# A change to a kernel

A Trainium2 kernel in Tile. Each change is traced through the code before it is run; then its result is given, and at the end why.

## The inputs

From the reference program:

~~~python
D_MODEL = 1024
BATCH = 1
SEQ = 256
DEPTH = 2
DEC_BATCH = 1
DEC_SEQ = 64
PAST_LEN = 256
CHUNK = 64
N_MIXERS = 2
N_CONV_LAYERS = (DEPTH + N_MIXERS - 1) // N_MIXERS
N_ATTN_LAYERS = DEPTH // N_MIXERS
CONV_WIDTH = 3
N_HEADS = 16
HEAD_DIM = D_MODEL // N_HEADS
D_FF = 2816
Q_BLOCK = 128
FFN_RESIDUAL = 0.5
NORM_EPS = 1e-6
FORGET_BIAS_MEAN = 3.0
NEG_INF = -1e30
kernel_name = "conv_fox_macaron_stream_step"
_drawn_inputs = setup_inputs
def setup_inputs(seed: int = 0) -> dict:
    key = jax.random.key(seed)
    ks = jax.random.split(key, 18)
    nrm = lambda k, shape: jax.random.normal(k, shape, jnp.float32)
    D, H, F = D_MODEL, N_HEADS, D_FF
    return {
        "x_prompt": nrm(ks[0], (BATCH, SEQ, D)),
        "x_sample": nrm(ks[1], (DEC_BATCH, DEC_SEQ, D)),
        "state_conv": nrm(ks[2], (N_CONV_LAYERS, DEC_BATCH, CONV_WIDTH - 1, D)),
        "cache_k": nrm(ks[3], (N_ATTN_LAYERS, DEC_BATCH, PAST_LEN, H, HEAD_DIM)),
        "cache_v": nrm(ks[4], (N_ATTN_LAYERS, DEC_BATCH, PAST_LEN, H, HEAD_DIM)),
        "cache_logf": jax.nn.log_sigmoid(FORGET_BIAS_MEAN + 0.5 * nrm(ks[5], (N_ATTN_LAYERS, DEC_BATCH, PAST_LEN, H))),
        "norm_ffn": 1.0 + 0.05 * nrm(ks[6], (DEPTH, 2, D)),
        "ffn_w_in": nrm(ks[7], (DEPTH, 2, D, 2 * F)) * D ** -0.5,
        "ffn_w_out": nrm(ks[8], (DEPTH, 2, F, D)) * F ** -0.5,
        "norm_mix": 1.0 + 0.05 * nrm(ks[9], (DEPTH, D)),
        "conv_w_in": nrm(ks[10], (N_CONV_LAYERS, D, 3 * D)) * D ** -0.5,
        "conv_w": nrm(ks[11], (N_CONV_LAYERS, CONV_WIDTH, D)) * CONV_WIDTH ** -0.5,
        "conv_w_out": nrm(ks[12], (N_CONV_LAYERS, D, D)) * D ** -0.5,
        "attn_w_in": nrm(ks[13], (N_ATTN_LAYERS, D, 3 * D + H)) * D ** -0.5,
        "attn_b_f": FORGET_BIAS_MEAN + 0.5 * nrm(ks[14], (N_ATTN_LAYERS, H)),
        "q_norm": 1.0 + 0.05 * nrm(ks[15], (N_ATTN_LAYERS, HEAD_DIM)),
        "k_norm": 1.0 + 0.05 * nrm(ks[16], (N_ATTN_LAYERS, HEAD_DIM)),
        "attn_w_out": nrm(ks[17], (N_ATTN_LAYERS, D, D)) * D ** -0.5,
    }
def setup_inputs(seed=0):
    import zlib
    import numpy as np
    out = dict(_drawn_inputs(seed))
    spreads = {}
    factors = {'cache_logf': 8.0, 'q_norm': 6.966}
    for name, (base, spread) in spreads.items():
        noise = np.random.default_rng([zlib.crc32(name.encode()), seed]).standard_normal(out[name].shape)
        drawn = base * np.exp(spread * noise) if base else spread * noise
        out[name] = __import__('jax').numpy.asarray(drawn.astype(out[name].dtype))
    for name, factor in factors.items():
        out[name] = (out[name] * factor).astype(out[name].dtype)
    return out
~~~

## The kernel

This version passes the check below.

~~~python
from contextlib import ExitStack
import concourse.bass as bass
import concourse.tile as tile
from concourse import mybir
from concourse.masks import make_identity
from concourse._compat import with_exitstack
F32 = mybir.dt.float32
F32R = mybir.dt.float32r
I32 = mybir.dt.int32
BF16 = mybir.dt.bfloat16
AF = mybir.ActivationFunctionType
ALU = mybir.AluOpType
AX = mybir.AxisListType
PSUM = bass.MemoryType.PSUM
P = 128
D = 1024
KD = D // P
S = 256
TS = 64
T = S + TS
PAST = 256
H = 16
HD = 64
FF = 2816
KF = FF // P
CW = 256
KC = 8
NK = S + PAST + TS
NEG = -1e30
EPS = 1e-6
SEGS = ((0, S), (S, TS))
PRE = 4
LAT = dict(rstd=2.5, raw=1, norm=12, evac=4.5, soft=4.5, pt=1, vr=2, next=1.5)
TOKT = ((0, P), (P, P), (2 * P, TS))
TOKF = (0, P, T - P)
TOKA = tuple((t0, P) for t0 in TOKF)
WARM = (30, 14, 8)
PIECES = ((0, 2), (2, 5), (5, 8))
@with_exitstack
def trunk_kernel(
    ctx: ExitStack,
    tc: tile.TileContext,
    x_prompt, x_sample, state_conv, cache_k, cache_v, cache_logf,
    norm_ffn, ffn_w_in, ffn_w_out, norm_mix,
    conv_w_in, conv_w, conv_w_out,
    attn_w_in, attn_b_f, q_norm, k_norm, attn_w_out,
    y_prompt, y_sample, cs_prompt, cs_sample,
    k_prompt, v_prompt, f_prompt, k_sample, v_sample, f_sample,
):
    nc = tc.nc
    TT = nc.vector.tensor_tensor
    TSC = nc.vector.tensor_scalar
    STT = nc.vector.scalar_tensor_tensor
    const = ctx.enter_context(tc.tile_pool(name="const", bufs=1))
    wraw = ctx.enter_context(tc.tile_pool(name="wraw", bufs=3))
    whi = ctx.enter_context(tc.tile_pool(name="whi", bufs=3))
    wlo = ctx.enter_context(tc.tile_pool(name="wlo", bufs=3))
    tmp = ctx.enter_context(tc.tile_pool(name="tmp", bufs=2))
    ps_mm = ctx.enter_context(tc.tile_pool(name="ps_mm", bufs=4, space=PSUM))
    ps_aux = ctx.enter_context(tc.tile_pool(name="ps_aux", bufs=4, space=PSUM))
    def aux(name):
        return ps_aux.tile([P, 512], F32, tag="aux", name=name)
    def slab(wd, k0, nk, c0, cw=CW):
        return wd.rearrange("(k p) c -> p k c", p=P)[:, k0:k0 + nk, c0:c0 + cw]
    jobs = []
    def ffn_jobs(i, f):
        for jj in range(FF // CW):
            jobs.append((slab(ffn_w_in[i, f], 0, KC, jj * CW), KC, CW))
            jobs.append((slab(ffn_w_in[i, f], 0, KC, FF + jj * CW), KC, CW))
        for mp in range(D // CW):
            for k0 in range(0, KF, KC):
                nk = min(KC, KF - k0)
                jobs.append((slab(ffn_w_out[i, f], k0, nk, mp * CW), nk, CW))
    ffn_jobs(0, 0)
    for pp in range(D // CW):
        for part in (1, 2, 0):
            jobs.append((slab(conv_w_in[0], 0, KC, part * D + pp * CW), KC, CW))
    for mp in range(D // CW):
        jobs.append((slab(conv_w_out[0], 0, KC, mp * CW), KC, CW))
    ffn_jobs(0, 1)
    ffn_jobs(1, 0)
    jobs.append((slab(attn_w_in[0], 0, KC, 3 * D, H), KC, H))
    for pp in range(D // CW):
        for part in range(3):
            jobs.append((slab(attn_w_in[0], 0, KC, part * D + pp * CW), KC, CW))
    for mp in range(D // CW):
        jobs.append((slab(attn_w_out[0], 0, KC, mp * CW), KC, CW))
    ffn_jobs(1, 1)
    job_at = [0]
    loaded = [None]
    def open_slab():
        j = job_at[0]
        job_at[0] += 1
        src, nk, cw = jobs[j]
        raw = wraw.tile([P, KC, CW], F32, tag="wr", name=f"wr{j}")
        hi = whi.tile([P, KC, CW], F32R, tag="wh", name=f"wh{j}")
        lo = wlo.tile([P, KC, CW], F32R, tag="wl", name=f"wl{j}")
        r, h, l = raw[:, :nk, :cw], hi[:, :nk, :cw], lo[:, :nk, :cw]
        def load(ks):
            loaded[0] = nc.sync.dma_start(out=r[:, ks], in_=src[:, ks]).ins
        def high(ks, on_vector=False):
            if on_vector:
                nc.vector.tensor_copy(h[:, ks], r[:, ks])
            else:
                nc.scalar.copy(out=h[:, ks], in_=r[:, ks])
        def low(ks):
            TT(out=l[:, ks], in0=r[:, ks], in1=h[:, ks].bitcast(F32), op=ALU.subtract)
        return (hi, lo), nk, load, (high, low)
    ready = []
    def next_slab():
        if ready:
            return ready.pop(0)
        w, nk, load, split = open_slab()
        for k0 in range(0, nk, nk // 2):
            ks = slice(k0, k0 + nk // 2)
            load(ks)
            for part in split:
                part(ks)
        return w
    def mm3(ps, w, c0, m, kk, xh, xl, first, last):
        wh = w[0][:, kk, c0:c0 + m]
        wl = w[1][:, kk, c0:c0 + m]
        nc.tensor.matmul(ps, lhsT=wh, rhs=xh, start=first, stop=False)
        nc.tensor.matmul(ps, lhsT=wh, rhs=xl, start=False, stop=False)
        nc.tensor.matmul(ps, lhsT=wl, rhs=xh, start=False, stop=last)
    wones = const.tile([P, P], BF16, name="wones")
    nc.vector.memset(wones, 1.0)
    ident = const.tile([P, P], F32, name="ident")
    make_identity(nc, ident)
    made = nc.cur_bb.bb.instructions[-1]
    ones = const.tile([P, 1], F32, name="ones")
    nc.gpsimd.memset(ones, 1.0)
    init = tc.tile_pool(name="init", bufs=1)
    ipool = init.__enter__()
    veca = ipool.tile([32, P], F32, name="veca")
    vecb = ipool.tile([56, P], F32, name="vecb")
    xin = ipool.tile([P, 3, D], F32, name="xin")
    p0 = slice(0, PIECES[0][1] * P)
    rest = slice(PIECES[0][1] * P, D)
    nc.scalar.dma_start(out=veca, in_=norm_ffn.rearrange("a b (k p) -> (a b k) p", p=P))
    nc.scalar.dma_start(out=xin[0:TS, 2, p0], in_=x_sample[0, :, p0])
    nc.scalar.dma_start(out=xin[0:TS, 2, rest], in_=x_sample[0, :, rest])
    first = [open_slab() for _ in range(2)]
    for k0, k1 in PIECES:
        cc = slice(k0 * P, k1 * P)
        nc.sync.dma_start(out=xin[:, 0:2, cc], in_=x_prompt[0].rearrange("(c p) f -> p c f", p=P)[:, :, cc])
        first[0][2](slice(k0, k1))
    for k0 in (0, KC // 2):
        first[1][2](slice(k0, k0 + KC // 2))
    with tc.issue_after(loaded[0]):
        nc.sync.dma_start(out=vecb[0:16], in_=norm_mix.rearrange("a (k p) -> (a k) p", p=P))
        nc.sync.dma_start(out=vecb[16:40], in_=conv_w[0].rearrange("a (k p) -> (a k) p", p=P))
        nc.sync.dma_start(out=vecb[40:56], in_=state_conv[0, 0].rearrange("a (k p) -> (a k) p", p=P))
    act0 = const.tile([P, 1], F32, name="act0")
    nc.scalar.activation(act0, ones, AF.Silu)
    vecT = const.tile([P, 88], F32, name="vecT")
    def vectors(v, n, o):
        vps = aux("vps")
        nc.tensor.transpose(vps[:, 0:n], v, ident[:n, :n])
        nc.vector.tensor_copy(vecT[:, o:o + n], vps[:, 0:n])
    def g_ffn(i, f):
        return lambda k: vecT[:, (2 * i + f) * KD + k:(2 * i + f) * KD + k + 1]
    def g_mix(i):
        return lambda k: vecT[:, 32 + i * KD + k:32 + i * KD + k + 1]
    xT = const.tile([P, KD, T], F32, name="xT")
    xh = const.tile([P, KD, T], F32R, name="xh")
    xl = const.tile([P, KD, T], F32R, name="xl")
    state = {}
    def norm_tile(k, gain):
        g = gain(k)
        TSC(xh[:, k], xT[:, k], g, None, ALU.mult)
        STT(xl[:, k], xT[:, k], g, xh[:, k].bitcast(F32), ALU.mult, ALU.subtract)
        if k == 0:
            sqa = tmp.tile([P, T], F32, tag="sqa", name="sqa", bufs=1)
            state["sqa"] = sqa
            nc.scalar.activation(sqa, xT[:, k], AF.Square)
        else:
            sq = tmp.tile([P, T], F32, tag="sq", name="sq")
            nc.scalar.activation(sq, xT[:, k], AF.Square)
            TT(out=state["sqa"], in0=state["sqa"], in1=sq, op=ALU.add)
    def rsqrt_cols(y, t, m):
        TSC(y.bitcast(I32), m.bitcast(I32), -0.5, float(0x5F3759DF), ALU.mult, ALU.add)
        for _ in range(3):
            TT(out=t, in0=y, in1=y, op=ALU.mult)
            STT(t, t, -0.5, m, ALU.mult, ALU.mult)
            STT(y, t, 1.5, y, ALU.add, ALU.mult)
    def token_rstd(name):
        return spread_rstd(frame_rstd(name), name)
    def frame_rstd(name, ss=None):
        with tc.high_priority():
            if ss is None:
                ss = aux(f"ss_{name}")
                for c, t0 in enumerate(TOKF):
                    nc.tensor.matmul(ss[:, c:c + 1], lhsT=state["sqa"][:, t0:t0 + P], rhs=ones, start=True, stop=True)
            m = tmp.tile([P, 3], F32, tag="rm", name=f"m_{name}")
            t = tmp.tile([P, 3], F32, tag="rt", name=f"t_{name}")
            rt = tmp.tile([P, 3], F32, tag="rstdT", name=f"rT_{name}")
            TSC(m, ss[:, 0:3], 1.0 / D, EPS, ALU.mult, ALU.add)
            rsqrt_cols(rt, t, m)
        return rt
    def spread_rstd(rt, name, tiles=TOKA):
        with tc.high_priority():
            rp = aux(f"rp_{name}")
            for c, (t0, tn) in enumerate(tiles):
                nc.tensor.transpose(rp[:, t0:t0 + tn], rt[:tn, c:c + 1].to_broadcast([tn, P]), ident[:tn, :tn])
            R = tmp.tile([P, T], F32, tag="rstd", name=f"R_{name}", bufs=1)
            nc.vector.tensor_copy(R, rp[:, :T])
        return R
    xg = g_ffn(0, 0)
    head = [ps_mm.tile([P, 512], F32, tag="mm", name=f"head{m}") for m in range(2)]
    xss = const.tile([P, 3], F32, name="xss")
    nc.gpsimd.memset(xss, 1.0)
    xps = {}
    def transpose_in(k0, k1):
        for k in range(k0, k1):
            xps[k] = ps_mm.tile([P, 512], F32, tag="mm", name=f"xps{k}") if k % 4 == 3 else aux(f"xps{k}")
            for c, (t0, tn) in enumerate(TOKT):
                nc.tensor.transpose(xps[k][:, t0:t0 + tn], xin[:tn, c, k * P:(k + 1) * P], ident[:tn, :tn])
    def take_hi(k0, k1):
        for k in range(k0, k1):
            nc.scalar.activation(xh[:, k], xps[k][:, :T], AF.Copy, scale=xg(k))
    def take_lo(k0, k1):
        for k in range(k0, k1):
            STT(xl[:, k], xps[k][:, :T], xg(k), xh[:, k].bitcast(F32), ALU.mult, ALU.subtract)
    def keep(k0, k1):
        for k in range(k0, k1):
            nc.scalar.copy(out=xT[:, k], in_=xps[k][:, :T])
    def multiply(part, k0, k1, ms):
        for m in ms:
            w = first[m // 2][0][part == 2]
            x = xl if part == 1 else xh
            for k in range(k0, k1):
                nc.tensor.matmul(head[m][:, :T], lhsT=w[:, k, (m % 2) * P:(m % 2 + 1) * P], rhs=x[:, k],
                                 start=(part == 0 and k == 0), stop=(part == 2 and k == KD - 1))
    def warm(n):
        ps = aux("warm")
        for _ in range(n):
            nc.tensor.matmul(ps[:, 0:P], lhsT=wones, rhs=wones, start=True, stop=True)
    with tc.manual_schedule(engines={nc.tensor.engine, nc.scalar.engine, nc.vector.engine}):
        p0, p1, p2 = PIECES
        (_, _, _, split_a), (_, _, _, split_b) = first
        warm(WARM[0])
        vectors(veca, 32, 0)
        warm(WARM[1])
        transpose_in(*p0)
        take_hi(*p0)
        hi_a, lo_a = split_a
        hi_b, lo_b = split_b
        hi_a(slice(*p0), True)
        take_lo(*p0)
        lo_a(slice(*p0))
        keep(*p0)
        warm(WARM[2])
        multiply(0, *p0, (0, 1))
        multiply(1, *p0, (0, 1))
        transpose_in(*p1)
        take_hi(*p1)
        hi_a(slice(*p1))
        take_lo(*p1)
        lo_a(slice(*p1))
        keep(*p1)
        multiply(2, *p0, (0, 1))
        multiply(0, *p1, (0, 1))
        multiply(1, *p1, (0, 1))
        transpose_in(*p2)
        take_hi(*p2)
        hi_a(slice(*p2))
        take_lo(*p2)
        lo_a(slice(*p2))
        keep(*p2)
        multiply(2, *p1, (0, 1))
        for part in range(3):
            multiply(part, *p2, (0, 1))
        for c, (_, tn) in enumerate(TOKT):
            nc.scalar.activation(xin[:tn, c], xin[:tn, c], AF.Square, accum_out=xss[:tn, c:c + 1])
        halves = (slice(0, KC // 2), slice(KC // 2, KC))
        for ks in halves:
            hi_b(ks, True)
        for ks in halves:
            lo_b(ks)
        head += [ps_mm.tile([P, 512], F32, tag="mm", name=f"head{m}") for m in (2, 3)]
        multiply(0, 0, KD, (2, 3))
        multiply(1, 0, KD, (2, 3))
        rt = frame_rstd("f00", xss)
        multiply(2, 0, KD, (2,))
        state["R"] = spread_rstd(rt, "f00", TOKT)
        ready.append(next_slab())
        multiply(2, 0, KD, (3,))
        vectors(vecb, 56, 32)
    init.__exit__(None, None, None)
    lpast = const.tile([P, 2, H], F32, tag="lpast", name="lpast")
    gq = const.tile([P, 1], F32, tag="gq", name="gq")
    gk = const.tile([P, 1], F32, tag="gk", name="gk")
    bf = const.tile([P, H], F32, tag="bf", name="bf")
    small = ExitStack()
    small.enter_context(tc.issue_after(made))
    nc.gpsimd.dma_start(out=lpast, in_=cache_logf[0, 0].rearrange("(c p) h -> p c h", p=P))
    for g, src in ((gq, q_norm), (gk, k_norm)):
        for hh in range(2):
            nc.gpsimd.dma_start(out=g[hh * HD:(hh + 1) * HD], in_=src[0].rearrange("(d o) -> d o", o=1))
    nc.gpsimd.dma_start(out=bf, in_=attn_b_f.to_broadcast([P, H]))
    gkf = const.tile([P, HD], F32, tag="gkf", name="gkf")
    nc.gpsimd.dma_start(out=gkf, in_=k_norm.to_broadcast([P, HD]))
    small.close()
    mask1 = const.tile([P, 2 * P], F32, tag="mask1", name="mask1")
    nc.gpsimd.memset(mask1, 0.0)
    nc.gpsimd.affine_select(out=mask1[:, P:], in_=mask1[:, P:], compare_op=ALU.is_ge, fill=NEG,
                            base=0, pattern=[[-1, P]], channel_multiplier=1)
    masks = const.tile([P, PAST + TS], F32, tag="masks", name="masks")
    nc.gpsimd.memset(masks, 0.0)
    for hh in range(2):
        m = masks[hh * TS:(hh + 1) * TS, 0:TS]
        nc.gpsimd.affine_select(out=m, in_=m, compare_op=ALU.is_ge, fill=NEG, base=0,
                                pattern=[[-1, TS]], channel_multiplier=1)
    qa, ka = [], []
    for b in range(2):
        q = const.tile([P, 2, T], F32, tag=f"qa{b}", name=f"qa{b}")
        k = const.tile([P, 2, NK], F32, tag=f"ka{b}", name=f"ka{b}")
        for t in (q, k):
            nc.gpsimd.memset(t[0:HD, 1], 0.0)
            nc.gpsimd.memset(t[HD:P, 0], 0.0)
            nc.gpsimd.memset(t[HD:HD + 2, 0], 1.0)
            nc.gpsimd.memset(t[0:2, 1], 1.0)
        qa.append(q)
        ka.append(k)
    tri = const.tile([P, PAST + TS], F32, tag="tri", name="tri")
    nc.gpsimd.memset(tri, 1.0)
    nc.gpsimd.affine_select(out=tri, in_=tri, compare_op=ALU.is_ge, fill=0.0, base=0,
                            pattern=[[1, PAST + TS]], channel_multiplier=-1)
    tris = const.tile([P, TS], F32, tag="tris", name="tris")
    nc.gpsimd.memset(tris, 1.0)
    nc.gpsimd.affine_select(out=tris, in_=tris, compare_op=ALU.is_ge, fill=0.0, base=P - TS,
                            pattern=[[1, TS]], channel_multiplier=-1)
    nc.gpsimd.memset(tris[0:P - TS], 0.0)
    def ffn(i, f, next_gain, pool, head=None):
        gh = pool.tile([P, KF, T], F32R, tag="gh", name=f"gh{i}{f}")
        gl = pool.tile([P, KF, T], F32R, tag="gl", name=f"gl{i}{f}")
        R = None
        for jj in range(FF // CW):
            sl = []
            wa = None if head and jj == 0 else next_slab()
            for sub in range(2):
                if wa is None:
                    pa = head[sub]
                else:
                    pa = ps_mm.tile([P, 512], F32, tag="mm", name="pa")
                    for k in range(KD):
                        mm3(pa[:, :T], wa, sub * P, P, k, xh[:, k], xl[:, k], k == 0, k == KD - 1)
                if R is None:
                    R = state.pop("R") if head else token_rstd(f"f{i}{f}")
                at = tmp.tile([P, T], F32, tag="at", name="at")
                TT(out=at, in0=pa[:, :T], in1=R, op=ALU.mult)
                st = tmp.tile([P, T], F32, tag="st", name="st", bufs=3)
                nc.scalar.activation(st, at, AF.Silu)
                sl.append(st)
            wb = None if wa is None else next_slab()
            for sub in range(2):
                j = 2 * jj + sub
                if wb is None:
                    pb = head[2 + sub]
                else:
                    pb = ps_mm.tile([P, 512], F32, tag="mm", name="pb")
                    for k in range(KD):
                        mm3(pb[:, :T], wb, sub * P, P, k, xh[:, k], xl[:, k], k == 0, k == KD - 1)
                bt = tmp.tile([P, T], F32, tag="bt", name="bt")
                TT(out=bt, in0=pb[:, :T], in1=R, op=ALU.mult)
                TT(out=bt, in0=bt, in1=sl[sub], op=ALU.mult)
                nc.scalar.copy(out=gh[:, j], in_=bt)
                TT(out=gl[:, j], in0=bt, in1=gh[:, j].bitcast(F32), op=ALU.subtract)
        for mp in range(D // CW):
            po = [ps_mm.tile([P, 512], F32, tag="mm", name="po") for _ in range(2)]
            for k0 in range(0, KF, KC):
                nk = min(KC, KF - k0)
                w = next_slab()
                for sub in range(2):
                    for kk in range(nk):
                        k = k0 + kk
                        mm3(po[sub][:, :T], w, sub * P, P, kk, gh[:, k], gl[:, k], k == 0, k == KF - 1)
            for sub in range(2):
                m = 2 * mp + sub
                STT(xT[:, m], po[sub][:, :T], 0.5, xT[:, m], ALU.mult, ALU.add)
                if next_gain is not None:
                    norm_tile(m, next_gain)
                else:
                    final_out(m)
    def final_out(m):
        tp = aux("tpo")
        for c, (t0, tn) in enumerate(TOKT):
            nc.tensor.transpose(tp[:tn, c * P:(c + 1) * P], xT[:, m, t0:t0 + tn], ident)
        yo = tmp.tile([P, 3, P], F32, tag="yo", name="yo")
        nc.scalar.copy(out=yo[:, 0:2], in_=tp[:, 0:2 * P].rearrange("p (c f) -> p c f", f=P))
        nc.vector.tensor_copy(yo[:TS, 2], tp[:TS, 2 * P:3 * P])
        fs = slice(m * P, (m + 1) * P)
        nc.sync.dma_start(out=y_prompt[0].rearrange("(c p) f -> p c f", p=P)[:, :, fs], in_=yo[:, 0:2])
        nc.scalar.dma_start(out=y_sample[0, :, fs], in_=yo[:TS, 2])
    def out_proj(yh, yl, next_gain):
        for mp in range(D // CW):
            w = next_slab()
            po = [ps_mm.tile([P, 512], F32, tag="mm", name="pm") for _ in range(2)]
            for ks in ((range(KD - 1), range(KD - 1, KD)) if mp == 0 else (range(KD),)):
                for sub in range(2):
                    for k in ks:
                        mm3(po[sub][:, :T], w, sub * P, P, k, yh[:, k], yl[:, k], k == 0, k == KD - 1)
            for sub in range(2):
                m = 2 * mp + sub
                TT(out=xT[:, m], in0=po[sub][:, :T], in1=xT[:, m], op=ALU.add)
                norm_tile(m, next_gain)
    def conv_mixer(next_gain, pool):
        yh = pool.tile([P, KD, T], F32R, tag="yh", name="cyh")
        yl = pool.tile([P, KD, T], F32R, tag="yl", name="cyl")
        us = pool.tile([P, KD, 4], F32, tag="us", name="us")
        UO = (2, S + 4)
        W = T + 4
        R = R2 = None
        for pp in range(D // CW):
            ct, ut, cv = [], [], []
            for part in range(3):
                w = next_slab()
                for sub in range(2):
                    j = 2 * pp + sub
                    pc = ps_mm.tile([P, 512], F32, tag="mm", name="pc")
                    for k in range(KD):
                        mm3(pc[:, :T], w, sub * P, P, k, xh[:, k], xl[:, k], k == 0, k == KD - 1)
                    if R is None:
                        R = token_rstd("c")
                        R2 = tmp.tile([P, T], F32, tag="r2", name="r2", bufs=1)
                        TT(out=R2, in0=R, in1=R, op=ALU.mult)
                    if part == 0:
                        c = tmp.tile([P, T], F32, tag="at", name="ct")
                        TT(out=c, in0=pc[:, :T], in1=R2, op=ALU.mult)
                        ct.append(c)
                    elif part == 1:
                        u = pool.tile([P, W], F32, tag="u", name="u", bufs=3)
                        nc.gpsimd.memset(u[:, 0:2], 0.0)
                        hc = vecT[:, 72 + j:72 + j + 9:8]
                        nc.gpsimd.tensor_copy(u[:, S + 2:S + 4], hc)
                        for (t0, tn), o in zip(SEGS, UO):
                            TT(out=u[:, o:o + tn], in0=pc[:, t0:t0 + tn], in1=ct[sub][:, t0:t0 + tn], op=ALU.mult)
                        nc.gpsimd.tensor_copy(us[:, j, 0:2], u[:, S:S + 2])
                        nc.gpsimd.tensor_copy(us[:, j, 2:4], u[:, W - 2:W])
                        v = pool.tile([P, W - 2], F32, tag="cv", name="cv", bufs=3)
                        nc.scalar.activation(v, u[:, 0:W - 2], AF.Copy, scale=vecT[:, 48 + j:49 + j])
                        STT(v, u[:, 1:W - 1], vecT[:, 56 + j:57 + j], v, ALU.mult, ALU.add)
                        STT(v, u[:, 2:W], vecT[:, 64 + j:65 + j], v, ALU.mult, ALU.add)
                        cv.append(v)
                    else:
                        b = tmp.tile([P, T], F32, tag="bt", name="cbt")
                        TT(out=b, in0=pc[:, :T], in1=R, op=ALU.mult)
                        for (t0, tn), o in zip(SEGS, UO):
                            TT(out=b[:, t0:t0 + tn], in0=b[:, t0:t0 + tn], in1=cv[sub][:, o - 2:o - 2 + tn], op=ALU.mult)
                        nc.scalar.copy(out=yh[:, j], in_=b)
                        TT(out=yl[:, j], in0=b, in1=yh[:, j].bitcast(F32), op=ALU.subtract)
        out_proj(yh, yl, next_gain)
        ups = aux("ups")
        nc.tensor.transpose(ups[:32, 0:P], us.rearrange("p k c -> p (k c)"), ident)
        uo = tmp.tile([32, P], F32, tag="uo", name="uo", bufs=1)
        nc.vector.tensor_copy(uo, ups[:32, 0:P])
        for k in range(KD):
            nc.sync.dma_start(out=cs_prompt[0, 0, :, k * P:(k + 1) * P], in_=uo[4 * k:4 * k + 2])
            nc.sync.dma_start(out=cs_sample[0, 0, :, k * P:(k + 1) * P], in_=uo[4 * k + 2:4 * k + 4])
    def attn_mixer(next_gain, pool):
        yh = pool.tile([P, KD, T], F32R, tag="yh", name="ayh")
        yl = pool.tile([P, KD, T], F32R, tag="yl", name="ayl")
        nck = pool.tile([H, NK], F32, tag="nck", name="nck")
        cq = pool.tile([H, T], F32, tag="cq", name="cq")
        r2T = pool.tile([P, 3], F32, tag="r2T", name="r2T")
        st = {"decay": False, "rows": set(), "scored": [0] * KD, "v": set(), "done": [0] * KD}
        def gates(pf):
            fr = pool.tile([H, T], F32, tag="fr", name="fr")
            nc.scalar.copy(out=fr, in_=pf[:H, :T])
            yield 0.0, 0.8
            RT = frame_rstd("a")
            st["RT"] = RT
            yield 0.4, LAT["rstd"]
            st["R"] = spread_rstd(RT, "a")
            STT(r2T, RT, 1.0 / HD, RT, ALU.mult, ALU.mult)
            z = pool.tile([P, 3, H], F32, tag="fz", name="fz")
            a = pool.tile([P, 3, H], F32, tag="fa", name="fa")
            e = pool.tile([P, 3, H], F32, tag="fe", name="fe")
            s2 = pool.tile([P, 3, H], F32, tag="fs2", name="fs2")
            lf = pool.tile([P, 3, H], F32, tag="lf", name="lf")
            pft = aux("pft")
            for c, t0 in enumerate(TOKF):
                nc.tensor.transpose(pft[:, c * H:(c + 1) * H], fr[:, t0:t0 + P], ident[:H, :H])
            TT(out=z, in0=pft[:, 0:3 * H].rearrange("p (c h) -> p c h", h=H),
               in1=RT[:, :, None].to_broadcast([P, 3, H]), op=ALU.mult)
            TT(out=z, in0=z, in1=bf[:, None, :].to_broadcast([P, 3, H]), op=ALU.add)
            STT(a, z, -1.0, z, ALU.mult, ALU.min)
            nc.scalar.activation(e, a, AF.Exp)
            TSC(a, e, 2.0, None, ALU.add)
            nc.vector.reciprocal(out=a, in_=a)
            TT(out=e, in0=e, in1=a, op=ALU.mult)
            TT(out=s2, in0=e, in1=e, op=ALU.mult)
            TSC(a, s2, 1.0 / 15, 1.0 / 13, ALU.mult, ALU.add)
            for n in (11, 9, 7, 5, 3, 1):
                TT(out=a, in0=a, in1=s2, op=ALU.mult)
                TSC(a, a, 1.0 / n, None, ALU.add)
            TT(out=e, in0=e, in1=a, op=ALU.mult)
            TSC(z, z, 0.0, None, ALU.min)
            STT(lf, e, -2.0, z, ALU.mult, ALU.add)
            nc.gpsimd.dma_start(out=f_prompt[0, 0].rearrange("(c p) h -> p c h", p=P), in_=lf[:, 0:2])
            nc.gpsimd.dma_start(out=f_sample[0, 0], in_=lf[P - TS:P, 2])
            yield 0.8, 8.0
            cp = aux("cp")
            nc.tensor.matmul(cp[:H, 0:S], lhsT=lf[:, 0], rhs=tri[:, 0:S], start=True, stop=False)
            nc.tensor.matmul(cp[:H, P:S], lhsT=lf[:, 1], rhs=tri[:, 0:S - P], start=False, stop=True)
            cs = aux("cs")
            nc.tensor.matmul(cs[:H, 0:PAST + TS], lhsT=lpast[:, 0], rhs=tri, start=True, stop=False)
            nc.tensor.matmul(cs[:H, P:PAST + TS], lhsT=lpast[:, 1], rhs=tri[:, 0:PAST + TS - P], start=False, stop=False)
            nc.tensor.matmul(cs[:H, PAST:PAST + TS], lhsT=lf[:, 2], rhs=tris, start=False, stop=True)
            TSC(nck[:, 0:S], cp[:H, 0:S], -8.0, None, ALU.mult)
            TSC(nck[:, S:T], cs[:H, PAST:PAST + TS], -8.0, None, ALU.mult)
            TSC(nck[:, T:NK], cs[:H, 0:PAST], -8.0, None, ALU.mult)
            TSC(cq[:, 0:S], cp[:H, 0:S], 8.0, None, ALU.mult)
            TSC(cq[:, S:T], cs[:H, PAST:PAST + TS], 8.0, None, ALU.mult)
            st["decay"] = True
            yield 1.8, 0.0
        def decay_rows(p):
            while not (st["decay"] and (p < 2 or st["scored"][p - 2] == 2)):
                yield 0.0, 0.0
            b = p % 2
            for hh in range(2):
                h = 2 * p + hh
                row = HD if hh == 0 else 0
                nc.sync.dma_start(out=ka[b][row:row + 1, hh], in_=nck[h:h + 1])
                nc.sync.dma_start(out=qa[b][row + 1:row + 2, hh], in_=cq[h:h + 1])
            yield 0.0, 4.0
            st["rows"].add(p)
        def qk_heads(p, pq, pk, kpast, vpast, vtok):
            b, fs = p % 2, slice((p % 2) * P, (p % 2 + 1) * P)
            qk = pool.tile([P, 2, T], F32, tag="qk", name=f"qk{p}", bufs=2)
            for j, pc in enumerate((pq, pk)):
                nc.scalar.copy(out=qk[:, j], in_=pc[:, :T])
            yield 0.0, LAT["raw"]
            m = tmp.tile([P, 2, 3, 2], F32, tag="qm", name=f"m{p}")
            t = tmp.tile([P, 2, 3, 2], F32, tag="qt", name=f"t{p}")
            y = tmp.tile([P, 2, 3, 2], F32, tag="qy", name=f"y{p}")
            qkn = []
            for j in range(2):
                tp = aux(f"qt{p}{j}")
                for c, t0 in enumerate(TOKF):
                    nc.tensor.transpose(tp[:, c * P:(c + 1) * P], qk[:, j, t0:t0 + P], ident)
                n = pool.tile([P, 6, HD], F32, tag=f"qkn{j}", name=f"n{p}{j}", bufs=2)
                nc.scalar.copy(out=n.rearrange("p n d -> p (n d)"), in_=tp[:, 0:3 * P])
                sq = tmp.tile([P, 6, HD], F32, tag="yo", name=f"sq{p}{j}")
                nc.gpsimd.tensor_tensor(out=sq, in0=n, in1=n, op=ALU.mult)
                nc.vector.tensor_reduce(out=m[:, j].rearrange("p c h -> p (c h)"), in_=sq, op=ALU.add, axis=AX.X)
                qkn.append(n)
            for j in range(2):
                TT(out=m[:, j], in0=m[:, j], in1=r2T[:, :, None].to_broadcast([P, 3, 2]), op=ALU.mult)
            TSC(m, m, EPS, None, ALU.add)
            rsqrt_cols(y, t, m)
            for j in range(2):
                TT(out=y[:, j], in0=y[:, j], in1=st["RT"][:, :, None].to_broadcast([P, 3, 2]), op=ALU.mult)
                TT(out=qkn[j], in0=qkn[j],
                   in1=y[:, j].rearrange("p c h -> p (c h)")[:, :, None].to_broadcast([P, 6, HD]), op=ALU.mult)
            ktok = pool.tile([P, 3, P], F32, tag="ktok", name="ktok", bufs=2)
            nc.gpsimd.tensor_tensor(out=ktok.rearrange("p c (h d) -> p (c h) d", d=HD), in0=qkn[1],
                                    in1=gkf[:, None, :].to_broadcast([P, 6, HD]), op=ALU.mult)
            hs = slice(2 * p, 2 * p + 2)
            kd = ktok.rearrange("p c (h d) -> p c h d", d=HD)
            nc.sync.dma_start(out=k_prompt[0, 0].rearrange("(c p) h d -> p c h d", p=P)[:, :, hs], in_=kd[:, 0:2])
            nc.sync.dma_start(out=k_sample[0, 0][:, hs], in_=kd[P - TS:P, 2])
            yield 0.64, LAT["norm"]
            while p >= 2 and st["scored"][p - 2] < 2:
                yield 0.0, 0.0
            kps = aux("kps")
            for c in range(2):
                nc.tensor.transpose(kps[:, c * P:(c + 1) * P], kpast[:, c, fs], ident)
            nc.scalar.copy(out=ka[b][0:HD, 0, T:NK], in_=kps[0:HD, 0:PAST])
            nc.vector.tensor_copy(ka[b][HD:P, 1, T:NK], kps[HD:P, 0:PAST])
            for n, g, dst in zip(qkn, (gq, gk), (qa[b], ka[b])):
                np_ = aux("np")
                for c, t0 in enumerate(TOKF):
                    nc.tensor.transpose(np_[:, t0:t0 + P], n[:, 2 * c:2 * c + 2], ident)
                nc.scalar.activation(dst[0:HD, 0, 0:T], np_[0:HD, :T], AF.Copy, scale=g[0:HD])
                TSC(dst[HD:P, 1, 0:T], np_[HD:P, :T], g[HD:P], None, ALU.mult)
            yield 0.85, LAT["evac"]
            while p not in st["rows"]:
                yield 0.0, 0.0
            yield from attend(p, vpast, vtok)
        def softmax(sc, mk, qn, kn, name):
            pt = pool.tile([P, kn], F32, tag=f"p{name[0]}", name=f"p{name}", bufs=2)
            s_ = pool.tile([P, 2], F32, tag=f"st{name[0]}", name=f"st{name}", bufs=2)
            nm, sm = s_[:, 0:1], s_[:, 1:2]
            nc.vector.tensor_tensor_reduce(out=pt[:, :kn], in0=sc, in1=mk, scale=-0.125, scalar=3.0e38,
                                           op0=ALU.add, op1=ALU.min, accum_out=nm)
            nc.scalar.activation(pt[:, :kn], pt[:, :kn], AF.Exp, bias=nm, scale=-1.0, accum_out=sm)
            nc.vector.reciprocal(out=sm, in_=sm)
            TSC(pt[:, :kn], pt[:, :kn], sm, None, ALU.mult)
            return pt
        def attend(p, vpast, vtok):
            b = p % 2
            pr = []
            ss = aux("ss")
            for hh in range(2):
                nc.tensor.matmul(ss[hh * TS:(hh + 1) * TS, 0:PAST + TS], lhsT=qa[b][:, hh, S:T], rhs=ka[b][:, hh, S:NK],
                                 start=True, stop=True)
            ps = softmax(ss[:, 0:PAST + TS], masks, P, PAST + TS, f"s{p}")
            for hh in range(2):
                for qt in range(2):
                    sc = aux("sc")
                    kn = (qt + 1) * P
                    nc.tensor.matmul(sc[:, :kn], lhsT=qa[b][:, hh, qt * P:(qt + 1) * P], rhs=ka[b][:, hh, 0:kn],
                                     start=True, stop=True)
                    pr.append(softmax(sc[:, :kn], mask1[:, 2 * P - kn:], P, kn, f"{2 * hh + qt}_{p}"))
                if hh == 0:
                    yield 1.2, LAT["next"]
            st["scored"][p] = 2
            yield 0.65, LAT["soft"]
            pst = pool.tile([P, 3, P], F32, tag="pst", name=f"pst{p}", bufs=1)
            tp = aux("tps")
            nc.tensor.transpose(tp[:TS, 0:P], ps[:, 0:TS], ident)
            for c in range(2):
                nc.tensor.transpose(tp[:, (c + 1) * P:(c + 2) * P], ps[:, TS + c * P:TS + (c + 1) * P], ident)
            nc.scalar.copy(out=pst[:TS, 0], in_=tp[:TS, 0:P])
            nc.scalar.copy(out=pst[:, 1:3], in_=tp[:, P:3 * P].rearrange("p (c q) -> p c q", q=P))
            ppt = []
            for hh in range(2):
                tp = aux("tpp")
                nc.tensor.transpose(tp[:, 0:P], pr[2 * hh][:, 0:P], ident)
                nc.tensor.transpose(tp[:, P:2 * P], pr[2 * hh + 1][:, 0:P], ident)
                nc.tensor.transpose(tp[:, 2 * P:3 * P], pr[2 * hh + 1][:, P:2 * P], ident)
                pp_ = pool.tile([P, 3, P], F32, tag=f"ppt{hh}", name=f"ppt{p}{hh}", bufs=1)
                nc.scalar.copy(out=pp_, in_=tp[:, 0:3 * P].rearrange("p (c q) -> p c q", q=P))
                ppt.append(pp_)
            yield 1.0, LAT["pt"]
            while p not in st["v"]:
                yield 0.0, 0.0
            oT = aux("oT")
            hd = [(slice(hh * HD, (hh + 1) * HD), slice(b * P + hh * HD, b * P + (hh + 1) * HD)) for hh in range(2)]
            for c, (k0, q0) in enumerate(((0, 0), (0, P), (1, P))):
                for hh, (r, hc) in enumerate(hd):
                    nc.tensor.matmul(oT[r, q0:q0 + P], lhsT=vtok[:, k0, hc], rhs=ppt[hh][:, c],
                                     start=(c != 2), stop=(c != 1))
            for c in range(3):
                for hh, (r, hc) in enumerate(hd):
                    q = slice(hh * TS, (hh + 1) * TS)
                    if c == 0:
                        nc.tensor.matmul(oT[r, S:T], lhsT=vtok[:TS, 2, hc], rhs=pst[:TS, 0, q], start=True, stop=False)
                    else:
                        nc.tensor.matmul(oT[r, S:T], lhsT=vpast[:, c - 1, hc], rhs=pst[:, c, q], start=False, stop=(c == 2))
            nc.scalar.copy(out=yh[:, p], in_=oT[:, :T])
            TT(out=yl[:, p], in0=oT[:, :T], in1=yh[:, p].bitcast(F32), op=ALU.subtract)
            yield 0.7, 1.2
            st["done"][p] = 6
        def values(p, pv, vtok):
            fs = slice((p % 2) * P, (p % 2 + 1) * P)
            vr = tmp.tile([P, T], F32, tag="at", name="vr")
            TT(out=vr, in0=pv[:, :T], in1=st["R"], op=ALU.mult)
            yield 0.0, LAT["vr"]
            vps = aux("vps")
            for c, (t0, tn) in enumerate(TOKT):
                nc.tensor.transpose(vps[:tn, c * P:(c + 1) * P], vr[:, t0:t0 + tn], ident)
            nc.scalar.copy(out=vtok[:, 0:2, fs], in_=vps[:, 0:2 * P].rearrange("p (c f) -> p c f", f=P))
            nc.scalar.copy(out=vtok[:TS, 2, fs], in_=vps[:TS, 2 * P:3 * P])
            if p % 2 == 1:
                vf = slice((p - 1) * P, (p + 1) * P)
                vd = v_prompt[0, 0].rearrange("(c p) h d -> p c (h d)", p=P)
                nc.sync.dma_start(out=vd[:, :, vf], in_=vtok[:, 0:2])
                nc.sync.dma_start(out=v_sample[0, 0].rearrange("t h d -> t (h d)")[:, vf], in_=vtok[:TS, 2])
            yield 0.32, 1.2
            st["v"].add(p)
        MM3 = 0.41
        def project(w, sub, name, out):
            pc = ps_mm.tile([P, 512], F32, tag="mm", name=name)
            out.append(pc)
            for k in range(KD):
                mm3(pc[:, :T], w, sub * P, P, k, xh[:, k], xl[:, k], k == 0, k == KD - 1)
                yield MM3
        def dense():
            w = next_slab()
            pf = ps_mm.tile([P, 512], F32, tag="mm", name="pf")
            for k in range(KD):
                mm3(pf[:H, :T], w, 0, H, k, xh[:, k], xl[:, k], k == 0, k == KD - 1)
                yield MM3
            side.append([gates(pf), 0.0])
            for p in range(KD):
                side.append([decay_rows(p), 0.0])
            wq, wk = next_slab(), next_slab()
            for pp in range(D // CW):
                wv = next_slab()
                kpast = const.tile([P, 2, CW], F32, tag="kpast", name="kpast", bufs=2)
                vpast = const.tile([P, 2, CW], F32, tag="vpast", name="vpast", bufs=2)
                vtok = pool.tile([P, 3, CW], F32, tag="vtok", name="vtok", bufs=2)
                pf_ = slice(pp * CW, (pp + 1) * CW)
                with tc.issue_after(loaded[0]):
                    nc.sync.dma_start(out=kpast, in_=cache_k[0, 0].rearrange("(c p) h d -> p c (h d)", p=P)[:, :, pf_])
                    nc.sync.dma_start(out=vpast, in_=cache_v[0, 0].rearrange("(c p) h d -> p c (h d)", p=P)[:, :, pf_])
                for sub in range(2):
                    out = []
                    yield from project(wq, sub, "pq", out)
                    yield from project(wk, sub, "pk", out)
                    side.append([qk_heads(2 * pp + sub, *out, kpast, vpast, vtok), 0.0])
                if pp + 1 < D // CW:
                    wq, wk = next_slab(), next_slab()
                for sub in range(2):
                    out = []
                    yield from project(wv, sub, "pv", out)
                    side.append([values(2 * pp + sub, *out, vtok), 0.0])
            po = []
            for m in range(PRE):
                if m % 2 == 0:
                    w = next_slab()
                po.append((w, ps_mm.tile([P, 512], F32, tag="mm", name="pm")))
                for k in range(KD - 2):
                    while st["done"][k] < 6:
                        yield None
                    mm3(po[m][1][:, :T], w, (m % 2) * P, P, k, yh[:, k], yl[:, k], k == 0, False)
                    yield MM3
            for m in range(D // P):
                if m % 2 == 0 and m >= PRE:
                    w = next_slab()
                if m >= PRE:
                    po.append((w, ps_mm.tile([P, 512], F32, tag="mm", name="pm")))
                for k in range(KD - 2 if m < PRE else 0, KD):
                    while st["done"][k] < 6:
                        yield None
                    mm3(po[m][1][:, :T], po[m][0], (m % 2) * P, P, k, yh[:, k], yl[:, k], k == 0, k == KD - 1)
                    yield MM3
                TT(out=xT[:, m], in0=po[m][1][:, :T], in1=xT[:, m], op=ALU.add)
                norm_tile(m, next_gain)
        side = []
        now, gen = 0.0, dense()
        with tc.manual_schedule(engines={nc.tensor.engine}):
            while gen is not None or side:
                progress = False
                for task in list(side):
                    if task[1] <= now:
                        try:
                            cost, delay = next(task[0])
                        except StopIteration:
                            side.remove(task)
                            progress = True
                            break
                        now += cost
                        task[1] = now + delay
                        if cost or delay:
                            progress = True
                            break
                if progress:
                    continue
                cost = None
                if gen is not None:
                    try:
                        cost = next(gen)
                    except StopIteration:
                        gen = None
                now += 0.1 if cost is None else cost
    with tc.tile_pool(name="f00", bufs=1) as pool:
        ffn(0, 0, g_mix(0), pool, head)
    with tc.tile_pool(name="cm", bufs=1) as pool:
        conv_mixer(g_ffn(0, 1), pool)
    with tc.tile_pool(name="f01", bufs=1) as pool:
        ffn(0, 1, g_ffn(1, 0), pool)
        ffn(1, 0, g_mix(1), pool)
    with tc.tile_pool(name="am", bufs=1) as pool:
        attn_mixer(g_ffn(1, 1), pool)
    with tc.tile_pool(name="f11", bufs=1) as pool:
        ffn(1, 1, None, pool)
_INS = ['x_prompt', 'x_sample', 'state_conv', 'cache_k', 'cache_v', 'cache_logf',
        'norm_ffn', 'ffn_w_in', 'ffn_w_out', 'norm_mix',
        'conv_w_in', 'conv_w', 'conv_w_out',
        'attn_w_in', 'attn_b_f', 'q_norm', 'k_norm', 'attn_w_out']
_OUTS = [((1, S, D), 'float32'), ((1, TS, D), 'float32'),
         ((1, 1, 2, D), 'float32'), ((1, 1, 2, D), 'float32'),
         ((1, 1, S, H, HD), 'float32'), ((1, 1, S, H, HD), 'float32'), ((1, 1, S, H), 'float32'),
         ((1, 1, TS, H, HD), 'float32'), ((1, 1, TS, H, HD), 'float32'), ((1, 1, TS, H), 'float32')]
def kernel(**inputs):
    import numpy as _np
    import concourse.bacc as _bacc
    import concourse.tile as _tile
    from concourse import mybir as _mybir
    from concourse.bass_utils import run_bass_kernel_spmd as _run
    nc = _bacc.Bacc("TRN2", target_bir_lowering=False, num_devices=1)
    arrays, args = {}, []
    for name in _INS:
        a = _np.ascontiguousarray(inputs[name])
        arrays[f"in_{name}_dram"] = a
        args.append(nc.dram_tensor(f"in_{name}_dram", a.shape, _mybir.dt.from_np(a.dtype), kind="ExternalInput").ap())
    for i, (shape, dtype) in enumerate(_OUTS):
        dt = _mybir.dt.from_np(_np.dtype(dtype))
        args.append(nc.dram_tensor(f"out_{i}_dram", shape, dt, kind="ExternalOutput").ap())
    with _tile.TileContext(nc) as tc:
        trunk_kernel(tc, *args)
    r = _run(nc, [arrays], core_ids=[0])
    return tuple(r.results[0][f"out_{i}_dram"] for i in range(len(_OUTS)))
~~~

## The check

Each version is built for the chip and then run in the instruction-level simulator with its race detector on. The run must end, and the outputs must be finite and agree with the reference within bounds. A version can fail by a data race, a semaphore race, a deadlock, NaN or inf, wrong values, a read of memory that it has not written, or a refusal by the build. The simulator fills memory that was never written with NaN and refuses most reads of bytes that still belong to an earlier tile. Tile gives a tile its slot at its first write; tiles of one tag take their slots in the order in which the code first writes them, while other ready work may be reordered; a deadlock over slots is found when the kernel is built.

## Change 1, to the kernel above

~~~diff
--- before.py
+++ after.py
@@ -123,15 +123,15 @@
         nc.tensor.matmul(ps, lhsT=wh, rhs=xh, start=first, stop=False)
         nc.tensor.matmul(ps, lhsT=wh, rhs=xl, start=False, stop=False)
         nc.tensor.matmul(ps, lhsT=wl, rhs=xh, start=False, stop=last)
-    wones = const.tile([P, P], BF16, name="wones")
+    init = tc.tile_pool(name="init", bufs=1)
+    ipool = init.__enter__()
+    wones = ipool.tile([P, P], BF16, name="wones")
     nc.vector.memset(wones, 1.0)
     ident = const.tile([P, P], F32, name="ident")
     make_identity(nc, ident)
-    made = nc.cur_bb.bb.instructions[-1]
     ones = const.tile([P, 1], F32, name="ones")
     nc.gpsimd.memset(ones, 1.0)
-    init = tc.tile_pool(name="init", bufs=1)
-    ipool = init.__enter__()
+    mean = const.tile([P, P], F32R, name="mean")
     veca = ipool.tile([32, P], F32, name="veca")
     vecb = ipool.tile([56, P], F32, name="vecb")
     xin = ipool.tile([P, 3, D], F32, name="xin")
@@ -185,7 +185,27 @@
             STT(t, t, -0.5, m, ALU.mult, ALU.mult)
             STT(y, t, 1.5, y, ALU.add, ALU.mult)
     def token_rstd(name):
-        return spread_rstd(frame_rstd(name), name)
+        with tc.high_priority():
+            sh = tmp.tile([P, T], F32R, tag="sq", name=f"sh_{name}")
+            sl = tmp.tile([P, T], F32R, tag="sq", name=f"sl_{name}")
+            nc.scalar.copy(out=sh, in_=state["sqa"])
+            TT(out=sl, in0=state["sqa"], in1=sh.bitcast(F32), op=ALU.subtract)
+            ms = aux(f"ms_{name}")
+            nc.tensor.matmul(ms[:, :T], lhsT=mean, rhs=sh, start=True, stop=False)
+            nc.tensor.matmul(ms[:, :T], lhsT=mean, rhs=sl, start=False, stop=True)
+            m = tmp.tile([P, T], F32, tag="at", name=f"wm_{name}")
+            t = tmp.tile([P, T], F32, tag="at", name=f"wt_{name}")
+            R = tmp.tile([P, T], F32, tag="rstd", name=f"R_{name}", bufs=1)
+            TSC(m, ms[:, :T], EPS, None, ALU.add)
+            rsqrt_cols(R, t, m)
+        return R
+    meant = [None]
+    def gate(pa, R):
+        at = tmp.tile([P, T], F32, tag="at", name="at")
+        TT(out=at, in0=pa[:, :T], in1=R, op=ALU.mult)
+        st = tmp.tile([P, T], F32, tag="st", name="st", bufs=3)
+        nc.scalar.activation(st, at, AF.Silu)
+        return st
     def frame_rstd(name, ss=None):
         with tc.high_priority():
             if ss is None:
@@ -195,7 +215,9 @@
             m = tmp.tile([P, 3], F32, tag="rm", name=f"m_{name}")
             t = tmp.tile([P, 3], F32, tag="rt", name=f"t_{name}")
             rt = tmp.tile([P, 3], F32, tag="rstdT", name=f"rT_{name}")
-            TSC(m, ss[:, 0:3], 1.0 / D, EPS, ALU.mult, ALU.add)
+            mean_on = nc.gpsimd if ss is xss else nc.vector
+            mean_on.tensor_scalar(m, ss[:, 0:3], 1.0 / D, EPS, ALU.mult, ALU.add)
+            meant[0] = nc.cur_bb.bb.instructions[-1]
             rsqrt_cols(rt, t, m)
         return rt
     def spread_rstd(rt, name, tiles=TOKA):
@@ -255,7 +277,7 @@
         multiply(1, *p0, (0, 1))
         transpose_in(*p1)
         take_hi(*p1)
-        hi_a(slice(*p1))
+        hi_a(slice(*p1), True)
         take_lo(*p1)
         lo_a(slice(*p1))
         keep(*p1)
@@ -264,7 +286,7 @@
         multiply(1, *p1, (0, 1))
         transpose_in(*p2)
         take_hi(*p2)
-        hi_a(slice(*p2))
+        hi_a(slice(*p2), True)
         take_lo(*p2)
         lo_a(slice(*p2))
         keep(*p2)
@@ -282,18 +304,19 @@
         multiply(0, 0, KD, (2, 3))
         multiply(1, 0, KD, (2, 3))
         rt = frame_rstd("f00", xss)
-        multiply(2, 0, KD, (2,))
         state["R"] = spread_rstd(rt, "f00", TOKT)
+        gated = [gate(head[m], state["R"]) for m in range(2)]
+        multiply(2, 0, KD, (2, 3))
         ready.append(next_slab())
-        multiply(2, 0, KD, (3,))
         vectors(vecb, 56, 32)
     init.__exit__(None, None, None)
+    TSC(mean, ident, 0.0, 1.0 / D, ALU.mult, ALU.add)
     lpast = const.tile([P, 2, H], F32, tag="lpast", name="lpast")
     gq = const.tile([P, 1], F32, tag="gq", name="gq")
     gk = const.tile([P, 1], F32, tag="gk", name="gk")
     bf = const.tile([P, H], F32, tag="bf", name="bf")
     small = ExitStack()
-    small.enter_context(tc.issue_after(made))
+    small.enter_context(tc.issue_after(meant[0]))
     nc.gpsimd.dma_start(out=lpast, in_=cache_logf[0, 0].rearrange("(c p) h -> p c h", p=P))
     for g, src in ((gq, q_norm), (gk, k_norm)):
         for hh in range(2):
@@ -301,7 +324,6 @@
     nc.gpsimd.dma_start(out=bf, in_=attn_b_f.to_broadcast([P, H]))
     gkf = const.tile([P, HD], F32, tag="gkf", name="gkf")
     nc.gpsimd.dma_start(out=gkf, in_=k_norm.to_broadcast([P, HD]))
-    small.close()
     mask1 = const.tile([P, 2 * P], F32, tag="mask1", name="mask1")
     nc.gpsimd.memset(mask1, 0.0)
     nc.gpsimd.affine_select(out=mask1[:, P:], in_=mask1[:, P:], compare_op=ALU.is_ge, fill=NEG,
@@ -332,6 +354,7 @@
     nc.gpsimd.affine_select(out=tris, in_=tris, compare_op=ALU.is_ge, fill=0.0, base=P - TS,
                             pattern=[[1, TS]], channel_multiplier=-1)
     nc.gpsimd.memset(tris[0:P - TS], 0.0)
+    small.close()
     def ffn(i, f, next_gain, pool, head=None):
         gh = pool.tile([P, KF, T], F32R, tag="gh", name=f"gh{i}{f}")
         gl = pool.tile([P, KF, T], F32R, tag="gl", name=f"gl{i}{f}")
@@ -348,11 +371,7 @@
                         mm3(pa[:, :T], wa, sub * P, P, k, xh[:, k], xl[:, k], k == 0, k == KD - 1)
                 if R is None:
                     R = state.pop("R") if head else token_rstd(f"f{i}{f}")
-                at = tmp.tile([P, T], F32, tag="at", name="at")
-                TT(out=at, in0=pa[:, :T], in1=R, op=ALU.mult)
-                st = tmp.tile([P, T], F32, tag="st", name="st", bufs=3)
-                nc.scalar.activation(st, at, AF.Silu)
-                sl.append(st)
+                sl.append(gated[sub] if wa is None else gate(pa, R))
             wb = None if wa is None else next_slab()
             for sub in range(2):
                 j = 2 * jj + sub
~~~

### Trace

1. Hunks in order.
   - `init` pool opens earlier. `wones` moves from `const` to `ipool`, `made` goes, and a `mean` tile `[P, P]` F32R is declared in `const`.
   - `token_rstd` is rewritten: `sh`/`sl` (tag `sq`), `ms` (tag `aux`), `wm`/`wt` (tag `at`), `R` (tag `rstd`). A helper `gate` is added.
   - `frame_rstd` moves one `tensor_scalar` to GpSimd for `xss` and records `meant[0]`.
   - `hi_a` for pieces 1 and 2 moves to Vector.
   - The order around `spread_rstd` changes, and `gated` is computed early.
   - `TSC(mean, ident, 0.0, 1.0 / D, ...)` follows the init exit.
   - `issue_after(meant[0])` now covers all mask and `qa`/`ka` setup.
   - `ffn` takes `gated[sub]` or calls `gate`.

2. Does `wones` outlive its pool? Its readers are `warm(WARM[0])`, `warm(WARM[1])` and `warm(WARM[2])`, all inside the manual block before `init.__exit__`. No later call to `warm` exists. A later tile in that space must wait for these matmuls through the tracked release.

3. Space. Steady growth is small (`mean` 512 B replaces `wones` 256 B), but the attention phase looks near the limit, so bytes per partition, with small tiles rounded to 32:
   - `const`: ident 512, ones 32, mean 512, act0 32, vecT 352, xT/xh/xl 30720, xss 32, lpast 128, gq/gk 64, bf 64, gkf 256, mask1 1024, masks 1280, qa 5120, ka 9216, tri 1280, tris 256, kpast 4096, vpast 4096. Sum 59072.
   - Slabs: 3 pools × 3 × 8192 = 73728.
   - `tmp`: sqa 1280, sq 2560, rm/rt/rstdT 192, rstd 1280, at 2560, st 3840, bt 2560, r2 1280, uo 512, yo 3072, qm/qt/qy 384. Sum 19520.
   - `am`: yh/yl 20480, nck 2304, cq 1280, r2T 32, fr 1280, five gate tiles 960, qk 5120, qkn 6144, ktok 3072, ps 2560, p0 to p3 6144, st tags 320, pst 1536, ppt 3072, vtok 6144. Sum 60448.
   - Total 212768. The Trainium skill's SBUF page gives about 208 KiB usable on trn2 after the descriptor scratch, which is 212992. About 224 B remain. Keeping `wones` in `const` as well would have made 213024. The ffn pools (2 × 28160 = 56320) are smaller than `am`. During init, only 13.5 KiB of `ipool` stands beside `const`, the slab pools and `tmp`. The sum fits, narrowly.

4. Who writes `mean` before its first read? Only `TSC(mean, ident, 0.0, 1.0 / D, ALU.mult, ALU.add)`, after the init exit. The first reader is `token_rstd("c")` in `conv_mixer`, since `ffn(0, 0)` takes `state.pop("R")`. `ident` is finite, so every element is 0·x + 2^-10. The output is F32R written by Vector, the same producer form as `xh`. Written in time, with an exact value.

5. Rewritten `token_rstd`, numerically. `sh` is the rounded copy of `sqa`, and `sl` is the remainder. Two matmuls with `lhsT=mean` sum over 128 partitions: `ms[q, t] = sum_p (sh + sl)/1024`, the mean square, equal in all rows q. Adding EPS then matches the old `1.0 / D, EPS`. The first matmul has `start=True`, the second `start=False`, both on columns 0:320 of one bank, so they form one group. `rsqrt_cols(R, t, m)` runs the same seed and three iterations, now on `[P, 320]`. `R` is already spread, so no transpose is owed.

6. Can `sq` (2 slots) deadlock there? The last norm tiles use sq6 and sq7. `sh` needs sq6's slot, freed by the add into `sqa`. `sl` needs sq7's, freed by the last add, and both already depend on the final `sqa`. Next phase, norm tile k = 0 rewrites `sqa` (bufs=1) after `sh` and `sl` have read it, and k = 1 takes a slot once the matmul has read `sh`. No cycle. F32 and F32R tiles sharing the tag have equal 1280 B sizes.

7. Can `at` (2 slots) deadlock? In ffn: `wm`, `wt`, then `at` for sub 0. `wm` and `wt` die when `rsqrt_cols` ends, and `at` needs `R`, which is its end anyway. In conv: `token_rstd("c")` runs before `ct[0]`; then `ct[0]` and `ct[1]` occupy both slots until part 1 reads them, and no `token_rstd` falls between because `R` is set. For pp = 1 two more `ct` follow the same way. In attention `frame_rstd`/`spread_rstd` is used, not `token_rstd`, so only `vr` takes `at`. `R_c` (tag `rstd`, one slot) is written after the last `bt` multiply of `ffn(0, 0)`, which precedes the norm feeding it.

8. GpSimd `tensor_scalar`: `mean_on = nc.gpsimd if ss is xss`. `xss` is an SBUF `const` tile and `m` is SBUF, so no PSUM operand reaches GpSimd. For `frame_rstd("a")`, `ss` is PSUM and Vector is chosen. All three `xss` columns are written: `memset(xss, 1.0)`, then `accum_out=xss[:tn, c:c + 1]`. Engine order between the memset, the accumulator writes and the read is Tile's dependency on `xss`.

9. `meant[0] = nc.cur_bb.bb.instructions[-1]` follows that instruction directly, so it names a GpSimd instruction. It is set during `frame_rstd("f00", xss)`, before `small.enter_context`. Could the widened `issue_after` form a cycle? The gated instructions are DMAs, memsets and selects after it; the GpSimd work feeding it (`make_identity`, `ones`, `xss`) is outside the block. `tensor_scalar` waits for the ScalarE squares, which wait for PE transposes of `xin`. None needs the masks, `qa`, `ka` or `tri`.

10. Manual order of PE, ScalarE and Vector.
    - Piece 1: Vector runs `hi_a`, `take_lo`, `lo_a`. `hi_a` needs only the DMA, and `take_lo` needs ScalarE `take_hi` and the transposes. ScalarE runs `take_hi`, `keep`. No back edge. Piece 2 is alike.
    - Tail: squares (ScalarE), `hi_b`/`lo_b` (Vector), `multiply(0)` and `(1)` for heads 2 and 3 (PE), GpSimd mean, Vector rsqrt, PE spread, Vector copy to `R`, then `gate`. PE stops at the spread transposes until `rt`, which needs nothing later on PE.
    - `multiply(2, 0, KD, (2, 3))` uses `lo_b`, placed earlier on Vector.

11. `gate(head[m], state["R"])` reads heads 0 and 1. Their last matmuls are in `for part in range(3): multiply(part, *p2, (0, 1))`, with `stop` at part 2, k = 7, and no write follows. Are both read in time? They are traced before the gate, so Tile orders them. `head[2]` and `head[3]` sit in other slots (those of `xps3` and `xps7`, read by then), and the interleaved groups stay in separate banks.

12. `st` has 3 slots: `gated[0]`, `gated[1]` and one for jj = 1. The next `st` waits for the jj = 0 multiply `in1=sl[sub]`, which needs only `head[2]`, complete by then. `gated` is indexed only where `wa is None`, thus only in `ffn(0, 0)`.

13. Weighing: no fault was met. The riskiest new access is the read of `mean` and `sh`/`sl` in `token_rstd`, closed by `TSC(mean, ident, 0.0, 1.0 / D, ALU.mult, ALU.add)` and the two `sq` slots. The narrowest margin is the 224 B of SBUF. The forecast is a pass, with refusal for space as the main remaining doubt.

Verdict before the run: it passes the check (chance of passing: 85 in 100).

### Result

The version passed the check. It also gave the right result on a Trainium2 chip.

## Why change 1 passed

A near version was refused by the build:

~~~text
ValueError: Not enough space for pool "am" with 59.03125 kb per partition, max_allocated=0 in MemoryType.SB. There was 58.84375 kb per partition left
  Pool allocated at kernel.py:776
  line 804, in kernel: trunk_kernel(tc, *args)
~~~

From that version to this one:

~~~diff
--- before.py
+++ after.py
@@ -124,5 +124,7 @@
         nc.tensor.matmul(ps, lhsT=wh, rhs=xl, start=False, stop=False)
         nc.tensor.matmul(ps, lhsT=wl, rhs=xh, start=False, stop=last)
-    wones = const.tile([P, P], BF16, name="wones")
+    init = tc.tile_pool(name="init", bufs=1)
+    ipool = init.__enter__()
+    wones = ipool.tile([P, P], BF16, name="wones")
     nc.vector.memset(wones, 1.0)
     ident = const.tile([P, P], F32, name="ident")
@@ -131,6 +133,4 @@
     nc.gpsimd.memset(ones, 1.0)
     mean = const.tile([P, P], F32R, name="mean")
-    init = tc.tile_pool(name="init", bufs=1)
-    ipool = init.__enter__()
     veca = ipool.tile([32, P], F32, name="veca")
     vecb = ipool.tile([56, P], F32, name="vecb")
~~~

The binding place is SBUF in the attention phase. `const`, the three slab pools and `tmp` are still open when `am` is placed, and `am` needs 59.03125 kb, which is 60448 B. The near version had 58.84375 kb left, 60256 B, so it was 192 B short.

The only lines that differ move `wones` and the opening of `init`. There, `wones = const.tile([P, P], BF16, name="wones")` kept 128 × 2 = 256 B for the whole kernel beside the new `mean` tile. Here, `wones = ipool.tile([P, P], BF16, name="wones")` puts those bytes in a pool that `init.__exit__(None, None, None)` closes before `am` opens. That leaves 60512 B, so `am` fits with 64 B spare.

The move is safe because `wones` is read only by the three `warm(...)` calls, all before that exit. The rule is the builder's space check, shown by the message; the SBUF page gives only an approximate 208 KiB. For the values, `TSC(mean, ident, 0.0, 1.0 / D, ALU.mult, ALU.add)` writes `mean` before `token_rstd("c")` reads it.

The trace in hindsight. Step 3 decided it: its 60448 B for `am` equals the message's 59.03125 kb, and it saw that `wones` in `const` would not fit.

Two of its figures are false. "About 224 B remain": the message implies 60512 - 60448 = 64 B. The printed tiles do sum to the trace's figures, so the other 160 B lie in something not printed or in the exact limit. "only 13.5 KiB of `ipool`": 12288 + 512 + 512 + 256 = 13568 B, or 13.25 KiB.

The 224 B margin, which step 13 repeats, rested on the page's approximate limit. The pass settles the doubt about space, and the slot questions of steps 6, 7 and 12 for the build.

To carry over. When a change adds a tile to a pool that lives to the end of a nearly full kernel, add up in bytes all pools open at the largest phase, and check that any tile moved to a shorter-lived pool has its last reader before that pool closes.
